# A change to a kernel

A Trainium2 kernel in Tile. Each change is traced through the code before it is run; then its result is given, and at the end why.

## The inputs

From the reference program:

~~~python
D_MODEL = 1024
BATCH = 1
SEQ = 2048
DEPTH = 1
CHUNK = 64
D_MIX = D_MODEL
D_MLSTM = D_MIX // 2
D_S5 = D_MIX - D_MLSTM
MLSTM_HEADS = 4
MLSTM_HEAD_DIM = D_MLSTM // MLSTM_HEADS
CONV_WIDTH = 4
S5_GROUP = 16
S5_GROUPS = D_S5 // S5_GROUP
S5_STATE = 64
PLE_DIM = 256
N_EXPERT_GROUPS = 4
EXPERTS_PER_GROUP = 8
N_EXPERTS = N_EXPERT_GROUPS * EXPERTS_PER_GROUP
TOP_K = 2
D_EXPERT = D_MODEL // 2
MOE_BLOCK = 128
D_IN = 3 * D_MLSTM + 2 * MLSTM_HEADS + D_S5
DEEPNORM_ALPHA = (2 * DEPTH) ** 0.25
DEEPNORM_BETA = (8 * DEPTH) ** -0.25
EPS = 1e-5
kernel_name = 'hybrid_mlstm_s5_hmoe_deepnorm'
_first_inputs = setup_inputs
_narrow_inputs = setup_inputs
~~~

The reference program's inputs, by name, type and shape:

~~~text
x: float32 [1, 2048, 1024]
p: float32 [1, 1, 2048, 256]
w_in: float32 [1, 1024, 2056]
conv_w: float32 [1, 4, 512]
conv_b: float32 [1, 512]
w_q: float32 [1, 4, 128, 128]
w_k: float32 [1, 4, 128, 128]
b_i: float32 [1, 4]
b_f: float32 [1, 4]
mh_g: float32 [1, 512]
lam_re: float32 [1, 32, 64]
lam_im: float32 [1, 32, 64]
log_dt: float32 [1, 32]
b_re: float32 [1, 32, 64, 16]
b_im: float32 [1, 32, 64, 16]
c_re: float32 [1, 32, 16, 64]
c_im: float32 [1, 32, 16, 64]
d_skip: float32 [1, 32, 16]
w_glu: float32 [1, 512, 512]
b_glu: float32 [1, 512]
s5_g: float32 [1, 512]
w_out: float32 [1, 1024, 1024]
ln1_g: float32 [1, 1024]
ln1_b: float32 [1, 1024]
w_grp: float32 [1, 1024, 4]
b_grp: float32 [1, 4]
w_rt: float32 [1, 1024, 32]
b_rt: float32 [1, 32]
w_eg: float32 [1, 32, 1024, 512]
w_eu: float32 [1, 32, 1024, 512]
w_ed: float32 [1, 32, 512, 1024]
ln2_g: float32 [1, 1024]
ln2_b: float32 [1, 1024]
w_pg: float32 [1, 1024, 1024]
b_pg: float32 [1, 1024]
w_pp: float32 [1, 256, 1024]
ple_g: float32 [1, 1024]
~~~

## The kernel

This version passes the check below. Parts that the changes do not touch are left out, as marked.

~~~python
from contextlib import ExitStack
import concourse.bass as bass
import concourse.tile as tile
from concourse import mybir
from concourse._compat import with_exitstack
F32 = mybir.dt.float32
F32R = mybir.dt.float32r
BF16 = mybir.dt.bfloat16
FP16 = mybir.dt.float16
I32 = mybir.dt.int32
AF = mybir.ActivationFunctionType
OP = mybir.AluOpType
AX = mybir.AxisListType
PSUM = bass.MemoryType.PSUM
DRAM = bass.MemoryType.DRAM
S = 2048
D = 1024
DM = 512
H = 4
DH = 128
NT = 16
E = 32
ALPHA = 2.0 ** 0.25
EPS = 1e-5
PI = 3.141592653589793
class K:
    pass
def psum(k, ctx, **bufs):
    k.pb = bufs
    k.psp = ctx.enter_context(k.tc.tile_pool(name="ps", bufs=1, reuse_waits="tile", space=PSUM))
def ptile(k, tag, shape):
    return k.psp.tile(shape, F32, name=tag, tag=tag, bufs=k.pb[tag])
def split(nc, k, hi, lo, src):
    nc.scalar.activation(hi, src, AF.Copy)
    nc.vector.tensor_tensor(lo, src, hi.bitcast(F32), OP.subtract)
def mm3(nc, ps, l, r, start, stop):
    nc.tensor.matmul(ps, lhsT=l[0], rhs=r[0], start=start, stop=False)
    nc.tensor.matmul(ps, lhsT=l[0], rhs=r[1], start=False, stop=False)
    nc.tensor.matmul(ps, lhsT=l[1], rhs=r[0], start=False, stop=stop)
def bcast_row(ap, n, parts=128):
    return bass.AP(tensor=ap.tensor, offset=ap.offset, ap=[[0, parts], [1, n]])
def weight_units(k, src, kcs, n, per, gain=None):
    nc = k.nc
    units = []
    for u in range(0, kcs, per):
        raw = k.sb.tile([128, per, n], F32, name="wraw", tag="R", bufs=2)
        w = k.sb.tile([128, 2, per, n], F32R, name="wsp", tag="H", bufs=4)
        units.append((raw, w, u))
    def emit():
        for raw, w, u in units:
            nc.sync.dma_start(raw, src[:, u:u + per, :])
            for j in range(per):
                if gain is None:
                    split(nc, k, w[:, 0, j], w[:, 1, j], raw[:, j])
                else:
                    gc = gain[:, u + j:u + j + 1]
                    nc.scalar.activation(w[:, 0, j], raw[:, j], AF.Copy, scale=gc)
                    nc.vector.scalar_tensor_tensor(w[:, 1, j], raw[:, j], gc, w[:, 0, j].bitcast(F32),
                                                   OP.mult, OP.subtract)
                yield
    def get(kc, a=0, b=n):
        w = units[kc // per][1]
        return w[:, 0, kc % per, a:b], w[:, 1, kc % per, a:b]
    return get, emit()
def drain(g):
    for _ in g:
        pass
def step(g, n=1):
    for _ in range(n):
        if next(g, StopIteration) is StopIteration:
            return False
    return True
def load_x(k, src, t):
    nc = k.nc
    raw = k.s5.tile([128, 8, 128], F32, name="xraw", tag="xrw", bufs=2)
    nc.sync.dma_start(raw, src[t])
    xs = k.s5.tile([128, 2, 8, 128], F32R, name="xsp", tag="xs", bufs=2)
    split(nc, k, xs[:, 0], xs[:, 1], raw)
    return xs
def proj_tile(k, xs, getw, pieces):
    nc = k.nc
    out = []
    for a, b in pieces:
        ps = ptile(k, "mm", [128, 512])
        for kc in range(8):
            mm3(nc, ps[:, 0:b - a], (xs[:, 0, kc], xs[:, 1, kc]), getw(kc, a, b), kc == 0, kc == 7)
        out.append(ps[:, 0:b - a])
    return out
def cmul(nc, eng, o_r, o_i, a_r, a_i, b_r, b_i, t):
    eng.tensor_tensor(t[0], a_r, b_r, OP.mult)
    eng.tensor_tensor(t[1], a_i, b_i, OP.mult)
    eng.tensor_tensor(t[2], a_r, b_i, OP.mult)
    eng.tensor_tensor(t[3], a_i, b_r, OP.mult)
    eng.tensor_tensor(o_r, t[0], t[1], OP.subtract)
    eng.tensor_tensor(o_i, t[2], t[3], OP.add)
def s5_prepare(k, ins):
    nc, sb = k.nc, k.s5
    v = nc.vector
    def small(name, n=16):
        return sb.tile([128, n], F32, name=name, bufs=1)
    prm = sb.tile([128, 3, 16], F32, name="s5prm", bufs=1)
    nc.scalar.dma_start(prm, ins["s5prm"])
    bre = sb.tile([128, 2, 16, 16], F32, name="s5b", bufs=1)
    nc.scalar.dma_start(bre, ins["s5b"])
    cre = k.s5c = sb.tile([128, 2, 16, 16], F32, name="s5c", bufs=1)
    nc.scalar.dma_start(cre, ins["s5c"])
    dcol = k.s5d = sb.tile([32, 16], F32, name="s5d", bufs=1)
    nc.scalar.dma_start(dcol, ins["s5d"])
    eye = k.s5eye = sb.tile([32, 16], F32, name="s5eye", bufs=1)
# ... lines 110 to 129 left out
    cs = sb.tile([128, 2, 16], F32, name="cs", bufs=1)
# ... lines 131 to 136 left out
    P = k.s5P = sb.tile([128, 2, 16, 17], F32, name="s5P", bufs=1)
    tmp = [sb.tile([128, 16, 8], F32, name=f"ptmp{i}", bufs=1) for i in range(4)]
# ... lines 139 to 149 left out
    for j in range(4):
        n = sb.tile([128, 2, 16], F32, name=f"cs{j}", bufs=1)
# ... lines 152 to 178 left out
    bb = k.s5bb = sb.tile([128, 2, 16, 16], F32, name="s5bb", bufs=1)
    t4 = [sb.tile([128, 16, 16], F32, name=f"btmp{i}", bufs=1) for i in range(4)]
    crb, cib = (a.unsqueeze(2).to_broadcast([128, 16, 16]) for a in (cr, ci))
    cmul(nc, v, bb[:, 0], bb[:, 1], crb, cib, bre[:, 0], bre[:, 1], t4)
    blk = k.s5blk = sb.tile([128, 2, 16, 32], F32, name="s5blk", bufs=1)
    v.memset(blk, 0.0)
    for g in range(2):
        pp = slice(64 * g, 64 * g + 64)
        v.tensor_copy(blk[pp, 0, :, 16 * g:16 * g + 16], bb[pp, 0])
        v.tensor_scalar(blk[pp, 1, :, 16 * g:16 * g + 16], bb[pp, 1], -1.0, None, OP.mult)
    yield
    ph = k.s5ph = sb.tile([128, 2, 16, 128], F32, name="s5ph", bufs=1)
# ... lines 191 to 195 left out
    while n < 127:
        m = min(n, 127 - n)
        if n == 1:
            t = [sb.tile([128, 16, 64], F32, name=f"pht{i}", tag="T4", bufs=8) for i in range(4)]
# ... lines 200 to 205 left out
def s5_tables(k, q, T):
    nc, sb = k.nc, k.s5
    pr = slice(2 * q, 2 * q + 2)
    P, bb, cc = k.s5P, k.s5bb, k.s5c
    shp = [128, 2, 16, 16]
    wt = sb.tile([128, 2, 2, 256], F32, name="wt", tag="T4", bufs=8)
    tmp = [sb.tile([128, 2, 17, 16], F32, name=f"tmp{i}", tag=f"s5tmp{i}", bufs=1) for i in range(4)]
    def pw(c, a, b):
        return P[:, c, pr, a:b].unsqueeze(3).to_broadcast([128, 2, b - a, 16])
    def ch(m, c, n):
        return m[:, c, pr, :].unsqueeze(2).to_broadcast([128, 2, n, 16])
# ... lines 217 to 220 left out
    T.w = sb.tile([128, 2, 2, 2, 128], F32, name="w", tag="T4", bufs=8)
    for a in range(2):
        ps = ptile(k, "tr", [128, 2, 2, 128])
        for kt in range(2):
            for c in range(2):
                nc.tensor.transpose(ps[:, kt, c], wt[:, c, a, 128 * kt:128 * kt + 128], k.ident)
        nc.scalar.activation(T.w[:, a], ps, AF.Copy)
        yield
    T.ca = sb.tile([128, 2, 2, 272], F32, name="ca", tag="T4", bufs=8)
# ... lines 230 to 232 left out
    gs = sb.tile([32, 2, 368], F32, name="gs", bufs=1)
    nc.vector.memset(gs[:, :, 0:112], 0.0)
    ps = ptile(k, "st", [128, 2, 256])
    for a in range(2):
        for c in range(2):
            nc.tensor.matmul(ps[0:32, a], lhsT=k.s5blk[:, c, 2 * q + a], rhs=T.ca[:, c, a, 0:256],
                             start=c == 0, stop=c == 1)
    nc.scalar.activation(gs[:, :, 112:368], ps[0:32], AF.Copy)
    yield
    for a in range(2):
# ... lines 243 to 246 left out
    T.tp = sb.tile([128, 2, 2, 256], F32, name="tp", tag="T4", bufs=8)
# ... lines 248 to 253 left out
def s5_main(k, q, T):
    nc, sb = k.nc, k.s5
    v = nc.vector
    z = sb.tile([128, 16, 64], F32, name="z", tag="T4", bufs=8)
    nc.sync.dma_start(z, k.zd[:, :, 64 * q:64 * q + 64])
    yield
    zg = sb.tile([128, 4, 256], F32, name="zg", tag="T4", bufs=8)
    nc.scalar.activation(zg.rearrange("p g (t c) -> p g t c", c=16),
                         z.rearrange("p t (g c) -> p g t c", c=16), AF.Copy)
    yield
    u = sb.tile([128, 4, 2, 128], F32, name="u", tag="T4", bufs=8)
    for a in range(2):
        ps = ptile(k, "tr", [128, 2, 2, 128])
        for g in range(2):
            for kt in range(2):
                gg = 2 * a + g
                nc.tensor.transpose(ps[:, g, kt], zg[:, gg, 128 * kt:128 * kt + 128], k.ident)
        nc.scalar.activation(u[:, 2 * a:2 * a + 2], ps, AF.Copy)
        yield
    L = sb.tile([128, 2, 2, 128], F32, name="L", bufs=1)
    for a in range(2):
        ps = ptile(k, "st", [128, 2, 128])
        for c in range(2):
            for g in range(2):
# ... lines 278 to 283 left out
    t = [sb.tile([128, 2, 128], F32, name=f"t{i}", bufs=1) for i in range(4)]
    X = sb.tile([128, 2, 2, 128], F32, name="X", bufs=1)
# ... lines 286 to 292 left out
    Y = sb.tile([128, 2, 2, 128], F32, name="Y", bufs=1)
# ... lines 294 to 298 left out
    S_ = sb.tile([128, 2, 2, 128], F32, name="S", bufs=1)
# ... lines 300 to 308 left out
    gy = sb.tile([128, 16, 64], F32, name="gy", tag="T4", bufs=8)
    ps = ptile(k, "yb", [128, 2, 2, 256])
    for a in range(2):
# ... lines 312 to 316 left out
        for c in range(2):
            for g in range(2):
                pp = slice(64 * g, 64 * g + 64)
                nc.tensor.matmul(ps[:, g, a], lhsT=S_[pp, c, a], rhs=T.ca[pp, c, a, 16:272],
                                 start=False, stop=c == 1)
# ... lines 322 to 328 left out
def s5_stream(k, ins):
    for _ in s5_prepare(k, ins):
        yield
    T = [K() for _ in range(8)]
# ... lines 333 to 346 left out
def phase1(k, ins):
    nc = k.nc
    with ExitStack() as ctx:
        psum(k, ctx, mm=2, tr=2, st=2, yb=1)
        k.s5 = ctx.enter_context(k.tc.tile_pool(name="s5", bufs=1, reuse_waits="tile"))
        get_us, ld = weight_units(k, ins["w_us"], 8, 512, 4)
# ... lines 353 to 357 left out
        for t in range(NT):
# ... lines 359 to 364 left out
            zt = k.s5.tile([128, 520], F32, name="ev", tag="ev", bufs=2)
            nc.scalar.activation(zt[:, 0:512], ps, AF.Copy)
            nc.sync.dma_start(k.zd[:, 15 - t, :], zt[:, 0:512])
            for _ in range(2):
                if not k.s5_ready:
                    step(s5)
            if t >= 8:
                step(ld_v)
        while not k.s5_ready:
            step(s5)
        drain(ld_v)
        get_o, ld_o = weight_units(k, ins["w_oif"], 8, 520, 4)
        for t in range(NT):
# ... lines 378 to 380 left out
            vt = k.s5.tile([128, 520], F32, name="ev", tag="ev", bufs=2)
            nc.scalar.activation(vt[:, 0:512], ps, AF.Copy)
            nc.sync.dma_start(k.vod[128 * t:128 * t + 128, 0:512], vt[:, 0:512])
            step(s5, 4)
            step(k.fill)
            if t >= 8:
                step(ld_o)
        drain(ld_o)
        for t in range(NT):
# ... lines 390 to 393 left out
            ot = k.s5.tile([128, 520], F32, name="ev", tag="ev", bufs=2)
            nc.scalar.activation(ot[:, 0:260], p0, AF.Tanh, scale=0.5)
            nc.scalar.activation(ot[:, 260:512], p1[:, 0:252], AF.Tanh, scale=0.5)
            nc.scalar.activation(ot[:, 512:520], p1[:, 252:260], AF.Copy)
            nc.sync.dma_start(k.vod[128 * t:128 * t + 128, 512:1024], ot[:, 0:512])
            nc.vector.tensor_copy(k.gates[:, :, t], ot[:, 512:520].rearrange("p (a h) -> p a h", a=2))
            step(s5, 4)
            step(k.fill)
        drain(s5)
        drain(k.fill)
def glu_pass(k, ins):
    nc, v = k.nc, k.nc.vector
    with ExitStack() as ctx:
        psum(k, ctx, mm=3, tr=3, st=2)
        p = ctx.enter_context(k.tc.tile_pool(name="glu", bufs=1, reuse_waits="tile"))
        get_w, ld = weight_units(k, ins["w_glu"], 4, 512, 4)
        bg = p.tile([128, 512], F32, name="bglu")
        nc.scalar.dma_start(bg, bcast_row(ins["b_glu"], 512))
        drain(ld)
        G, GT = {}, {}
        def load(t):
            G[t] = p.tile([128, 512], F32, name="g", bufs=4)
            nc.sync.dma_start(G[t], k.gyd[128 * t:128 * t + 128])
        def tr(t):
            ps = ptile(k, "tr", [128, 4, 128])
            for c in range(4):
                nc.tensor.transpose(ps[:, c], G[t][:, 128 * c:128 * c + 128], k.ident)
            GT[t] = p.tile([128, 2, 4, 128], F32R, name="gt", bufs=2)
            split(nc, k, GT[t][:, 0], GT[t][:, 1], ps)
        for t in range(3):
            load(t)
        tr(0)
        for t in range(NT):
            if t == 2:
# ... lines 428 to 430 left out
            if t + 1 < NT:
                tr(t + 1)
            ps = ptile(k, "mm", [128, 512])
            for c in range(4):
                mm3(nc, ps, (GT[t][:, 0, c], GT[t][:, 1, c]), get_w(c), c == 0, c == 3)
            zb = p.tile([128, 512], F32, name="zb", bufs=2)
            v.tensor_tensor(zb, ps, bg, OP.add)
            nc.scalar.activation(zb, zb, AF.Tanh, scale=0.5)
            s2 = p.tile([128, 512], F32, name="s2", bufs=2)
            v.scalar_tensor_tensor(s2, zb, 1.0, G[t], OP.add, OP.mult)
            sq = p.tile([128, 2], F32, name="sq", bufs=2)
            nc.scalar.activation(zb, s2, AF.Square, accum_out=sq[:, 0:1])
            v.tensor_scalar(sq[:, 0:1], sq[:, 0:1], 1.0 / 512, 4 * EPS, OP.mult, OP.add)
            nc.gpsimd.tensor_tensor(sq[:, 1:2], sq[:, 0:1], k.mhalf[:, 0:1], OP.pow)
            nc.scalar.activation(s2, s2, AF.Copy, scale=sq[:, 1:2])
            nc.sync.dma_start(k.ysd[128 * t:128 * t + 128], s2)
def gate_prep(k, ins, p):
    nc, v = k.nc, k.nc.vector
    def t(name, shape=(64, 128)):
        return p.tile(list(shape), F32, name=name)
    ps = ptile(k, "tr", [128, 2, 128])
    for c in range(2):
        nc.tensor.transpose(ps[0:64, c], k.gates[:, c].rearrange("p t h -> p (t h)"), k.ident)
    ig, fg, ea, u, l = t("ig"), t("fg"), t("ea"), t("u"), t("l")
    v.tensor_scalar(ig, ps[0:64, 0], k.bif[:, 0:1], None, OP.add)
# ... lines 456 to 476 left out
    v.tensor_tensor_scan(cm, zero, g, -3.0e38, OP.add, OP.max)
    pr = ptile(k, "st", [128, 2, 128])
    nc.tensor.transpose(pr[0:1, 0, 0:64], bc[:, 127:128], k.ident[0:64, 0:64])
    nc.tensor.transpose(pr[0:1, 1, 0:64], cm[:, 127:128], k.ident[0:64, 0:64])
    row = t("row", (1, 3, 17, 4))
    v.memset(row[:, 2, 0], 0.0)
# ... lines 483 to 487 left out
    mrow = row[:, 2, 0:16].rearrange("p a b -> p (a b)")
    pm = ptile(k, "st", [128, 2, 128])
    nc.tensor.matmul(pm[:, 0, 0:64], lhsT=one[0:1, :], rhs=mrow, start=True, stop=True)
    k.mprev = k.const.tile([128, 64], F32, name="mprev")
    v.tensor_copy(k.mprev, pm[:, 0, 0:64])
    pm2 = ptile(k, "st", [128, 2, 128])
    nc.tensor.matmul(pm2[0:64, 0, 0:1], lhsT=mrow, rhs=one[0:1, 0:1], start=True, stop=True)
    mc = t("mc", (64, 1))
# ... lines 496 to 499 left out
    nc.scalar.activation(bc, bc, AF.Exp, scale=-1.0)
    pt = ptile(k, "tr", [128, 2, 128])
    nc.tensor.transpose(pt[:, 0, 0:64], g, k.ident[0:64, 0:64])
    nc.tensor.transpose(pt[:, 1, 0:64], bc, k.ident[0:64, 0:64])
    k.gcol, k.encol = k.const.tile([128, 64], F32, name="gcol"), k.const.tile([128, 64], F32, name="encol")
    v.tensor_copy(k.gcol, pt[:, 0, 0:64])
    v.tensor_copy(k.encol, pt[:, 1, 0:64])
def mlstm_pass(k, ins):
    nc, v = k.nc, k.nc.vector
    with ExitStack() as ctx:
        psum(k, ctx, mm=4, tr=2, yb=1)
        p = ctx.enter_context(k.tc.tile_pool(name="ml", bufs=1, reuse_waits="tile"))
        get_um, ld = weight_units(k, ins["w_um"], 8, 512, 4)
        cw = p.tile([128, 5, 4], F32, name="cw")
        nc.scalar.dma_start(cw, ins["convp"])
        mask = p.tile([128, 128], F32, name="mask")
        nc.scalar.dma_start(mask, ins["c_mask"])
        wqr = p.tile([128, 8, 128], F32, name="wqr", tag="x3r", bufs=2)
        nc.scalar.dma_start(wqr, ins["w_qk"])
        wq = p.tile([128, 2, 8, 128], F32R, name="wq")
        split(nc, k, wq[:, 0], wq[:, 1], wqr)
        X, UM, Q, KT = {}, {}, {}, {}
        def load(g):
            X[g] = p.tile([128, 2, 8, 256], F32R, name="x3", bufs=2)
            for a in range(2):
                raw = p.tile([128, 8, 128], F32, name="x3r", tag="x3r", bufs=2)
                nc.sync.dma_start(raw, ins["xt"][2 * g + a])
                split(nc, k, X[g][:, 0, :, 128 * a:128 * a + 128], X[g][:, 1, :, 128 * a:128 * a + 128], raw)
        load(0)
        drain(ld)
        C = p.tile([128, H, 129], F32, name="C", bufs=2)
        v.memset(C, 0.0)
        VT = [p.tile([128, H, 129], F32, name=f"vt{i}") for i in range(2)]
        for i in range(2):
            v.memset(VT[i][:, :, 128:129], 1.0)
        def proj(g):
            UM[g] = p.tile([128, H, 259], F32, name="um", bufs=2)
            if g == 0:
                v.memset(UM[g][:, :, 0:3], 0.0)
            else:
                v.tensor_copy(UM[g][:, :, 0:3], UM[g - 1][:, :, 256:259])
            acc = p.tile([128, H, 256], F32, name="acc", bufs=1)
            for h in range(H):
                ps = ptile(k, "mm", [128, 512])
                for kc in range(8):
                    wh, wl = get_um(kc, 128 * h, 128 * h + 128)
                    mm3(nc, ps[:, 0:256], (wh, wl), (X[g][:, 0, kc], X[g][:, 1, kc]), kc == 0, kc == 7)
                nc.scalar.activation(UM[g][:, h, 3:259], ps[:, 0:256], AF.Copy)
                v.tensor_scalar(acc[:, h], UM[g][:, h, 3:259], cw[:, 3, h:h + 1], cw[:, 4, h:h + 1], OP.mult, OP.add)
                for j in range(3):
                    v.scalar_tensor_tensor(acc[:, h], UM[g][:, h, j:j + 256], cw[:, j, h:h + 1], acc[:, h],
                                           OP.mult, OP.add)
                yield
            c2 = p.tile([128, H, 256], F32, name="c2", bufs=1)
            nc.scalar.activation(c2, acc, AF.Tanh, scale=0.5)
            v.scalar_tensor_tensor(c2, c2, 1.0, acc, OP.add, OP.mult)
            cs = p.tile([128, 2, H, 256], F32R, name="cs3", bufs=1)
            split(nc, k, cs[:, 0], cs[:, 1], c2)
            yield
            Q[g] = p.tile([128, H, 256], F32, name="qT", bufs=2)
            KT[g] = p.tile([128, H, 256], F32, name="kT", bufs=2)
            for h in range(H):
                for a, dst, sc in ((0, Q[g], 0.5), (1, KT[g], 0.5 * DH ** -0.5)):
                    ps = ptile(k, "mm", [128, 512])
                    mm3(nc, ps[:, 0:256], (wq[:, 0, 4 * a + h], wq[:, 1, 4 * a + h]),
                        (cs[:, 0, h], cs[:, 1, h]), True, True)
                    nc.scalar.activation(dst[:, h], ps[:, 0:256], AF.Copy, scale=sc)
                yield
        def chunk(j):
# ... lines 569 to 574 left out
            th = p.tile([128, 512], F32, name="tho", bufs=2)
            nc.sync.dma_start(th, k.vod[t0:t0 + 128, 512:1024])
            MB = p.tile([128, H, 128], F32, name="MB", bufs=2)
# ... lines 578 to 580 left out
            IB = MB
            Dm = p.tile([128, H, 128], F32, name="Dm", bufs=2)
            nc.gpsimd.tensor_tensor(Dm, MB, mask.unsqueeze(1).to_broadcast([128, H, 128]), OP.add)
            for h in range(H):
                nc.scalar.activation(IB[:, h], MB[:, h], AF.Exp, scale=-1.0, bias=k.mprev[:, 4 * j + h:4 * j + h + 1])
            for h in range(H):
                nc.scalar.activation(Dm[:, h], Dm[:, h], AF.Exp, scale=-1.0, bias=k.gcol[:, 4 * j + h:4 * j + h + 1])
            psS = ptile(k, "tr", [128, H, 128])
            for h in range(H):
                nc.tensor.matmul(psS[:, h], lhsT=kT[:, h], rhs=qT[:, h], start=True, stop=True)
            psK = ptile(k, "tr", [128, H, 128])
            for h in range(H):
                nc.tensor.transpose(psK[:, h], kT[:, h], k.ident)
            yield
            qi = p.tile([128, H, 128], F32, name="qi", bufs=1)
            nc.gpsimd.tensor_tensor(qi, qT, IB, OP.mult)
            P = p.tile([128, H, 128], F32, name="P", bufs=1)
            v.tensor_tensor(P, psS, Dm, OP.mult)
            kn = p.tile([128, H, 128], F32, name="kn", bufs=1)
            for h in range(H):
                nc.scalar.activation(kn[:, h], psK[:, h], AF.Copy, scale=Dm[:, h, 127:128])
            Cs = p.tile([128, H, 129], F32, name="Cs", bufs=1)
            for h in range(H):
                nc.scalar.activation(Cs[:, h], C[:, h], AF.Copy, scale=IB[:, h, 127:128])
            yield
            psA = ptile(k, "yb", [128, H, 256])
# ... lines 607 to 610 left out
            d4 = p.tile([128, 8, H], F32, name="d4", bufs=2)
# ... lines 612 to 615 left out
            t1 = p.tile([128, H, 128], F32, name="t1", bufs=2)
# ... lines 617 to 621 left out
            C = p.tile([128, H, 129], F32, name="C", bufs=2)
            v.tensor_tensor(C, psC[:, :, 0:129], Cs, OP.add)
            yield
            st = p.tile([128, H, 6], F32, name="st6", bufs=2)
            mv = p.tile([128, H, 2], F32, name="mv", bufs=2)
            for h in range(H):
                v.bn_stats(st[:, h], t1[:, h])
            for h in range(H):
                v.bn_aggr(mv[:, h], st[:, h])
            v.tensor_tensor(d4[:, 2], mv[:, :, 1], d4[:, 1], OP.mult)
            v.tensor_tensor(d4[:, 2], d4[:, 2], d4[:, 1], OP.mult)
# ... lines 633 to 637 left out
            y = p.tile([128, H, 128], F32, name="y3", bufs=1)
            for h in range(H):
                nc.scalar.activation(y[:, h], t1[:, h], AF.Identity, scale=d4[:, 4, h:h + 1], bias=d4[:, 5, h:h + 1])
            nc.sync.dma_start(k.ymd[t0:t0 + 128], y.rearrange("p h d -> p (h d)"))
            yield
        def chunks(g):
            a, b = chunk(2 * g), chunk(2 * g + 1)
            step(a, 4)
            yield
            for x in (a, b):
                for _ in x:
                    yield
        drain(proj(0))
        for g in range(8):
            if g + 1 < 8:
                load(g + 1)
            gens = [chunks(g)]
            if g + 1 < 8:
                gens.append(proj(g + 1))
            while gens:
                for x in list(gens):
                    if not step(x):
                        gens.remove(x)
def bcast_tile(k, p, src, n, name):
    t = p.tile([128, n], F32, name=name)
    k.nc.scalar.dma_start(t, bcast_row(src, n))
    return t
def layer_norm(k, p, r, g, b, out):
    nc, v = k.nc, k.nc.vector
    st = p.tile([128, 2, 6], F32, name="lnst", bufs=2)
    for i in range(2):
        v.bn_stats(st[:, i], r[:, 512 * i:512 * i + 512])
    m = p.tile([128, 5], F32, name="lnm", bufs=2)
    v.bn_aggr(m[:, 0:2], st)
    v.tensor_scalar(m[:, 2:3], m[:, 1:2], EPS, None, OP.add)
    nc.gpsimd.tensor_tensor(m[:, 3:4], m[:, 2:3], k.mhalf[:, 0:1], OP.pow)
    v.scalar_tensor_tensor(m[:, 4:5], m[:, 0:1], -1.0, m[:, 3:4], OP.mult, OP.mult)
    nc.scalar.activation(r, r, AF.Identity, scale=m[:, 3:4], bias=m[:, 4:5])
    nc.gpsimd.tensor_tensor(r, r, g, OP.mult)
    v.tensor_tensor(out, r, b, OP.add)
def route_consts(k, ins, p):
    nc = k.nc
    k.lg = p.tile([128, NT, 36], F32, name="lg")
    k.oh = p.tile([128, 2, NT, E], BF16, name="oh")
    for n, w in (("rc", 76), ("tokid", NT), ("b128", 16), ("keep", 512), ("iota", 128), ("tri", 128)):
        t = p.tile([128, w], F32, name=n)
        nc.scalar.dma_start(t, ins["c_" + n])
        setattr(k, n, t)
    k.trib = p.tile([128, 128], BF16, name="trib")
    nc.vector.tensor_copy(k.trib, k.tri)
    k.onesb = p.tile([128, 128], BF16, name="onesb")
    nc.vector.memset(k.onesb, 1.0)
    k.ecol = p.tile([E, 1], BF16, name="ecol")
    nc.vector.tensor_copy(k.ecol, k.tokid[0:E, 0:1])
def out_pass(k, ins):
    nc, v = k.nc, k.nc.vector
    with ExitStack() as ctx:
        psum(k, ctx, mm=4, tr=3, st=1)
        p = ctx.enter_context(k.tc.tile_pool(name="op", bufs=1, reuse_waits="tile"))
        route_consts(k, ins, p)
        gain = p.tile([128, 8], F32, name="gain")
        nc.scalar.dma_start(gain, ins["gain"])
        get_w, ld = weight_units(k, ins["w_out"], 8, 1024, 2, gain)
        g1 = bcast_tile(k, p, ins["ln1_g"], 1024, "g1")
        b1 = bcast_tile(k, p, ins["ln1_b"], 1024, "b1")
        br = p.tile([36, 1], F32, name="br")
        nc.scalar.dma_start(br, ins["b_r"])
        wr = p.tile([128, 8, 36], F32, name="wr")
        nc.scalar.dma_start(wr, ins["w_r"])
        M, MT, XN, X1 = {}, {}, {}, {}
        def load(t):
            M[t] = p.tile([128, 1024], F32, name="mix", tag="mix", bufs=2)
            nc.sync.dma_start(M[t][:, 0:512], k.ymd[128 * t:128 * t + 128])
            nc.sync.dma_start(M[t][:, 512:1024], k.ysd[128 * t:128 * t + 128])
            XN[t] = p.tile([128, 1024], F32, name="xn", bufs=2)
            nc.sync.dma_start(XN[t], ins["x"][128 * t:128 * t + 128])
        def mixt(t):
            MT[t] = p.tile([128, 2, 8, 128], F32R, name="mt", tag="mt", bufs=2)
            for a in range(2):
                ps = ptile(k, "tr", [128, 4, 128])
                for c in range(4):
                    nc.tensor.transpose(ps[:, c], M[t][:, 512 * a + 128 * c:512 * a + 128 * c + 128], k.ident)
                split(nc, k, MT[t][:, 0, 4 * a:4 * a + 4], MT[t][:, 1, 4 * a:4 * a + 4], ps)
        def proj(t):
            r = p.tile([128, 1024], F32, name="r", tag="r", bufs=2)
            for a in range(2):
                ps = ptile(k, "mm", [128, 512])
                for kc in range(8):
                    mm3(nc, ps, (MT[t][:, 0, kc], MT[t][:, 1, kc]), get_w(kc, 512 * a, 512 * a + 512),
                        kc == 0, kc == 7)
                v.scalar_tensor_tensor(r[:, 512 * a:512 * a + 512], XN[t][:, 512 * a:512 * a + 512], ALPHA, ps,
                                       OP.mult, OP.add)
            X1[t] = p.tile([128, 1024], F32, name="x1", bufs=2)
            layer_norm(k, p, r, g1, b1, X1[t])
            nc.sync.dma_start(k.x1d[128 * t:128 * t + 128], X1[t])
        def logits(t):
            xT = p.tile([128, 8, 128], F32, name="x1T", bufs=2)
            for a in range(2):
                ps = ptile(k, "tr", [128, 4, 128])
                for c in range(4):
                    nc.tensor.transpose(ps[:, c], X1[t][:, 512 * a + 128 * c:512 * a + 128 * c + 128], k.ident)
                nc.scalar.activation(xT[:, 4 * a:4 * a + 4], ps, AF.Copy)
            ps = ptile(k, "st", [128, 512])
            for kc in range(8):
                nc.tensor.matmul(ps[0:36, 0:128], lhsT=wr[:, kc], rhs=xT[:, kc], start=kc == 0, stop=kc == 7)
            lt = p.tile([36, 128], F32, name="lgT", bufs=2)
            nc.scalar.activation(lt, ps[0:36, 0:128], AF.Identity, bias=br)
            ps = ptile(k, "tr", [128, 512])
            nc.tensor.transpose(ps[:, 0:36], lt, k.ident[0:36, 0:36])
            v.tensor_copy(k.lg[:, t], ps[:, 0:36])
        load(0)
        load(1)
        drain(ld)
        mixt(0)
        for t in range(NT):
            if t + 2 < NT:
                load(t + 2)
            if t + 1 < NT:
                mixt(t + 1)
            proj(t)
            if t:
                logits(t - 1)
            if t % 4 == 0 and t:
                route(k, p, t - 4, t)
        ple = ple_pass(k, ins, p)
        next(ple)
        logits(NT - 1)
        route(k, p, NT - 4, NT)
        dispatch(k, ins)
        drain(ple)
def route(k, p, a, b):
    nc, v = k.nc, k.nc.vector
    n = b - a
    def t(name, *s):
        return p.tile([128, n, *s], F32, name="rt_" + name, bufs=2)
    def bc(x, m):
        return x.unsqueeze(2).to_broadcast([128, n, m])
    def red(o, i, op):
        v.tensor_reduce(o, i, AX.X, op)
    def first(vals, top, w, m, name):
        s = t(name + "s", m)
        v.tensor_tensor(s, vals, bc(top, m), OP.is_equal)
        v.tensor_tensor(s, s, w.unsqueeze(1).to_broadcast([128, n, m]), OP.mult)
        r = t(name + "r")
        red(r, s, OP.max)
        o = t(name + "o", m)
        v.tensor_tensor(o, s, bc(r, m), OP.is_equal)
        return o
    w4, w8 = k.rc[:, 0:4], k.rc[:, 4:12]
    gl = k.lg[:, a:b, 0:4]
    mx, e = t("mx"), t("e", 4)
    red(mx, gl, OP.max)
    v.tensor_tensor(e, gl, bc(mx, 4), OP.subtract)
    nc.scalar.activation(e, e, AF.Exp)
    se, me = t("se"), t("me")
    red(se, e, OP.add)
    red(me, e, OP.max)
    og = first(e, me, w4, 4, "g")
    v.reciprocal(se, se)
    v.tensor_tensor(me, me, se, OP.mult)
    pr = t("pr", 4, 8)
    v.tensor_tensor(pr, k.lg[:, a:b, 4:36].rearrange("p n (g j) -> p n g j", g=4),
                    og.unsqueeze(3).to_broadcast([128, n, 4, 8]), OP.mult)
    ei = t("ei", 8)
    red(ei, pr.rearrange("p n g j -> p n j g"), OP.add)
    m1, m2 = t("m1"), t("m2")
    red(m1, ei, OP.max)
    o1 = first(ei, m1, w8, 8, "a")
    v.scalar_tensor_tensor(ei, o1, -3.0e38, ei, OP.mult, OP.add)
    red(m2, ei, OP.max)
    o2 = first(ei, m2, w8, 8, "b")
    v.tensor_tensor(m2, m2, m1, OP.subtract)
    nc.scalar.activation(m2, m2, AF.Exp)
    v.tensor_scalar(m1, m2, 1.0, None, OP.add)
    v.reciprocal(m1, m1)
    v.tensor_tensor(k.ew[:, 0, a:b], me, m1, OP.mult)
    v.tensor_tensor(k.ew[:, 1, a:b], k.ew[:, 0, a:b], m2, OP.mult)
    for i, o in enumerate((o1, o2)):
        v.tensor_tensor(k.oh[:, i, a:b].rearrange("p n (g j) -> p n g j", g=4),
                        og.unsqueeze(3).to_broadcast([128, n, 4, 8]),
                        o.unsqueeze(2).to_broadcast([128, n, 4, 8]), OP.mult)
CAP3, CAP2 = 4, 14
NSTAT = E + CAP2 + CAP3
NOVF = 26
NB = NSTAT + NOVF
def dispatch(k, ins):
    nc, v = k.nc, k.nc.vector
    with ExitStack() as ctx:
        p = ctx.enter_context(k.tc.tile_pool(name="dp", bufs=1, reuse_waits="tile"))
        def t(name, *s, dt=F32):
            return p.tile(list(s), dt, name="dp_" + name)
        ohs = t("ohs", 128, NT, E, dt=BF16)
        v.tensor_tensor(ohs, k.oh[:, 0], k.oh[:, 1], OP.add)
        flat = ohs.rearrange("p t e -> p (t e)")
        psT = ptile(k, "mm", [128, 512])
        nc.tensor.matmul(psT, lhsT=k.onesb, rhs=flat, start=True, stop=True)
        psL = ptile(k, "mm", [128, 512])
        nc.tensor.matmul(psL, lhsT=k.trib, rhs=flat, start=True, stop=True)
        tot = t("tot", 128, E, NT)
# ... lines 837 to 842 left out
        v.scalar_tensor_tensor(key, cnt, float(E), k.rc[:, 12:44], OP.mult, OP.add)
        pst = ptile(k, "st", [128, 512])
        nc.tensor.transpose(pst[0:E, 0:128], key, k.ident)
        kc = t("kc", E, 1)
        v.tensor_copy(kc, pst[0:E, 0:1])
        lt = t("lt", E, E, dt=BF16)
        v.tensor_scalar(lt, key[0:E], kc, None, OP.is_lt)
        gt = t("gt", E, E)
        v.tensor_scalar(gt, key[0:E], kc, None, OP.is_gt)
        pc = t("pc", E, 1)
        v.tensor_reduce(pc, gt, AX.X, OP.add)
        psp = ptile(k, "st", [128, 512])
        nc.tensor.matmul(psp[:, 0:E], lhsT=k.onesb[0:E], rhs=lt, start=True, stop=True)
        ohp = t("ohp", E, E, dt=BF16)
        v.tensor_scalar(ohp, k.iota[0:E, 0:E], pc, None, OP.is_equal)
        pse = ptile(k, "tr", [128, 512])
        nc.tensor.matmul(pse[0:1, 0:E], lhsT=k.ecol, rhs=ohp, start=True, stop=True)
        v.tensor_copy(k.eid[:, 0:E], pse[0:1, 0:E])
# ... lines 861 to 879 left out
        v.tensor_copy(ob[:, 1], oi)
        pso = ptile(k, "st", [128, 512])
        for i in range(2):
            nc.tensor.transpose(pso[0:E, 128 * i:128 * i + 128], ob[:, i], k.ident)
        oc = t("oc", E, 2)
        v.tensor_copy(oc, pso[0:E, 0:256:128])
        m0, m1 = t("m0", E, E), t("m1", E, E, dt=BF16)
        v.tensor_scalar(m0, k.iota[0:E, 0:E], oc[:, 0:1], None, OP.is_ge)
        v.scalar_tensor_tensor(m1, k.iota[0:E, 0:E], oc[:, 1:2], m0, OP.is_lt, OP.mult)
        psv = ptile(k, "tr", [128, 512])
        nc.tensor.matmul(psv[0:1, 0:E], lhsT=k.ecol, rhs=m1, start=True, stop=True)
        v.tensor_copy(k.eid[:, E:2 * E], psv[0:1, 0:E])
# ... lines 892 to 899 left out
        def bt(x):
            return x.unsqueeze(1).to_broadcast([128, NT, E])
        V = t("V", 128, NT, E)
# ... lines 903 to 915 left out
        v.scalar_tensor_tensor(rf, gf, -128.0, de, OP.mult, OP.add)
        psi = ptile(k, "mm", [128, 512])
        for i in range(2):
            for tt in range(NT):
                o1 = p.tile([128, 128], FP16, name="o1", bufs=3)
                v.tensor_scalar(o1, k.iota, rf[:, i, tt:tt + 1], None, OP.is_equal)
                o2 = p.tile([128, NB], FP16, name="o2", bufs=3)
# ... lines 923 to 925 left out
EUNITS = [("g", 0), ("g", 1), ("u", 0), ("u", 1), ("d", 0), ("d", 1)]
RING = 8
def expert_src(k, ins, reg, name, half):
    if name == "d":
        w = ins["w_ed"][bass.ds(reg, 1), 256 * half:256 * half + 256]
    else:
        w = ins["w_eg" if name == "g" else "w_eu"][bass.ds(reg, 1), 512 * half:512 * half + 512]
    return w.rearrange("o (k p) n -> p (o k) n", p=128)
def unit_tiles(k, name):
    shape = [2, 1024] if name == "d" else [4, 512]
    raw = k.hp.tile([128] + shape, F32, name="eraw", tag="R", bufs=3)
    w = k.hp.tile([128, 2] + shape, F32R, name="ew", tag="H", bufs=RING)
    return raw, w
def unit_get(units, name, kc, a, b):
    per = 2 if name == "d" else 4
    w = units[name, kc // per]
    return w[:, 0, kc % per, a:b], w[:, 1, kc % per, a:b]
def split_unit(k, w, raw, pool=False):
    nc = k.nc
    nc.scalar.activation(w[:, 0], raw, AF.Copy)
    eng = nc.gpsimd if pool else nc.vector
    eng.tensor_tensor(w[:, 1], raw, w[:, 0].bitcast(F32), OP.subtract)
class Block:
    def __init__(self, k, idx, units, dst):
        self.k, self.idx, self.units, self.dst = k, idx, units, dst
    def gather(self):
        k = self.k
        self.x = k.mp.tile([128, 1024], F32, name="xg", bufs=2)
        k.nc.gpsimd.indirect_dma_start(out=self.x, out_offset=None, in_=k.x1d,
                                       in_offset=bass.IndirectOffsetOnAxis(ap=self.idx, axis=0))
    def tr(self):
        k = self.k
        self.xt = k.mp.tile([128, 2, 8, 128], F32R, name="xt", bufs=2)
        transpose8(k, self.x, self.xt)
    def up(self, name):
        k = self.k
        ps = ptile(k, "mm", [128, 512])
        for kc in range(8):
            mm3(k.nc, ps, (self.xt[:, 0, kc], self.xt[:, 1, kc]), unit_get(self.units, name, kc, 0, 512),
                kc == 0, kc == 7)
        if name == "g":
            self.h = k.mp.tile([128, 512], F32, name="h", bufs=2)
            k.nc.scalar.activation(self.h, ps, AF.Silu)
        else:
            k.nc.vector.tensor_tensor(self.h, self.h, ps, OP.mult)
    def ht(self):
        k = self.k
        self.hT = k.mp.tile([128, 2, 4, 128], F32R, name="hT", bufs=2)
        ps = ptile(k, "tr", [128, 4, 128])
        for c in range(4):
            k.nc.tensor.transpose(ps[:, c], self.h[:, 128 * c:128 * c + 128], k.ident)
        split(k.nc, k, self.hT[:, 0], self.hT[:, 1], ps)
    def down(self):
        k = self.k
        y = k.mp.tile([128, 1024], F32, name="y", bufs=2)
        for a in range(2):
            ps = ptile(k, "yo", [128, 512])
            for kc in range(4):
                mm3(k.nc, ps, (self.hT[:, 0, kc], self.hT[:, 1, kc]),
                    unit_get(self.units, "d", kc, 512 * a, 512 * a + 512), kc == 0, kc == 3)
            k.nc.scalar.activation(y[:, 512 * a:512 * a + 512], ps, AF.Copy)
        k.nc.scalar.dma_start(self.dst, y)
def transpose8(k, x, xt):
    for a in range(2):
        ps = ptile(k, "tr", [128, 4, 128])
        for c in range(4):
            k.nc.tensor.transpose(ps[:, c], x[:, 512 * a + 128 * c:512 * a + 128 * c + 128], k.ident)
        split(k.nc, k, xt[:, 0, 4 * a:4 * a + 4], xt[:, 1, 4 * a:4 * a + 4], ps)
def overflow(k, ins):
# ... lines 995 to 997 left out
    with k.tc.For_i(0, n, 1) as i:
# ... lines 999 to 1005 left out
        ic = k.mp.tile([128, 1], I32, name="ic")
        nc.vector.tensor_copy(ic, k.idx[:, bass.ds(i + NSTAT, 1)])
        b = Block(k, ic, units, rows[bass.ds(i + NSTAT, 1)].rearrange("o p n -> p (o n)"))
        b.gather()
        b.tr()
        b.up("g")
        b.up("u")
        b.ht()
        b.down()
def ple_pass(k, ins, p):
    nc = k.nc
    raw = k.sb.tile([128, 2, 1024], F32, name="wraw", tag="R", bufs=2)
    nc.sync.dma_start(raw, ins["w_pp"])
    w = p.tile([128, 2, 2, 1024], F32R, name="wpp")
    split(nc, k, w[:, 0], w[:, 1], raw)
    P = []
    def load(g):
        r = p.tile([128, 4, 2, 128], F32, name="pr", tag="mix", bufs=2)
        nc.sync.dma_start(r, ins["pt"][4 * g:4 * g + 4].rearrange("t p k n -> p t k n"))
        P.append(p.tile([128, 2, 4, 2, 128], F32R, name="pt", tag="mt", bufs=2))
        split(nc, k, P[g][:, 0], P[g][:, 1], r)
    load(0)
    load(1)
    yield
    for t in range(NT):
        o = p.tile([128, 1024], F32, name="po", tag="r", bufs=2)
        g, j = t // 4, t % 4
        for a in range(2):
            ps = ptile(k, "mm", [128, 512])
            sl = slice(512 * a, 512 * a + 512)
            for kc in range(2):
                mm3(nc, ps, (P[g][:, 0, j, kc], P[g][:, 1, j, kc]), (w[:, 0, kc, sl], w[:, 1, kc, sl]),
                    kc == 0, kc == 1)
            nc.scalar.activation(o[:, sl], ps, AF.Copy)
        nc.scalar.dma_start(k.pled[128 * t:128 * t + 128], o)
        if j == 3 and g + 2 < 4:
            load(g + 2)
def experts(k, ins):
    nc = k.nc
    caps = [3] * CAP3 + [2] * (CAP2 - CAP3) + [1] * (E - CAP2)
    base = [sum(caps[:i]) for i in range(E)]
    order = []
    for i in range(CAP2):
        order += [i, CAP2 + i]
    order += list(range(2 * CAP2, E))
    overflow(k, ins)
    seq = []
    for p in order:
        u = {}
        for name, half in EUNITS:
            seq.append((p, name, half, u))
    units = {p: seq[6 * i][3] for i, p in enumerate(order)}
    raws, done = {}, 0
    regs = {}
    def issue(i):
        if i >= len(seq) or i in raws:
            return
        p, name, half, u = seq[i]
        if p not in regs:
            regs[p] = nc.sync.value_load(k.eid[0:1, p:p + 1], min_val=0, max_val=E - 1)
        raw = k.hp.tile([128, 2, 1024] if name == "d" else [128, 4, 512], F32, name="eraw", tag="R", bufs=3)
        nc.sync.dma_start(raw, expert_src(k, ins, regs[p], name, half))
        raws[i] = raw
    alive = [0]
    def wstep(n=1):
        nonlocal done
        for _ in range(n):
# ... lines 1073 to 1077 left out
            w = k.hp.tile([128, 2, 2, 1024] if name == "d" else [128, 2, 4, 512], F32R, name="ew", tag="H",
# ... lines 1079 to 1093 left out
    wstep(6)
    blocks[0].tr()
    wstep(2)
    for b in range(n + 1):
# ... lines 1098 to 1104 left out
        if b + 1 < n:
            blocks[b + 1].tr()
        if b < n:
            blocks[b].up("u")
# ... lines 1109 to 1118 left out
def final(k, ins, out):
    nc, v = k.nc, k.nc.vector
    with ExitStack() as ctx:
        psum(k, ctx, mm=4, tr=4)
        p = ctx.enter_context(k.tc.tile_pool(name="fin", bufs=1, reuse_waits="tile"))
        W = []
# ... lines 1125 to 1132 left out
        gp = bcast_tile(k, p, ins["ple_g"], 1024, "gp")
        Y, XN, PL, X2, XT = {}, {}, {}, {}, {}
        def load(t):
            yy = k.hp.tile([128, 2, 1024], F32, name="yy", tag="R", bufs=3)
            Y[t] = [yy[:, 0], yy[:, 1]]
            for i in range(2):
                y = Y[t][i]
                nc.gpsimd.indirect_dma_start(out=y, out_offset=None, in_=k.yb,
                                             in_offset=bass.IndirectOffsetOnAxis(ap=k.dest[:, i, t:t + 1], axis=0))
            XN[t] = p.tile([128, 1024], F32, name="xn", bufs=2)
            nc.sync.dma_start(XN[t], k.x1d[128 * t:128 * t + 128])
        def ln(t):
            y0, y1 = Y[t]
            nc.scalar.activation(y0, y0, AF.Copy, scale=k.ew[:, 0, t:t + 1])
            v.scalar_tensor_tensor(y0, y1, k.ew[:, 1, t:t + 1], y0, OP.mult, OP.add)
            v.scalar_tensor_tensor(y0, XN[t], ALPHA, y0, OP.mult, OP.add)
            X2[t] = p.tile([128, 1024], F32, name="x2", bufs=3)
            layer_norm(k, p, y0, g2, b2, X2[t])
        def tr(t):
            XT[t] = k.hp.tile([128, 2, 8, 128], F32R, name="xt2", tag="H", bufs=RING)
            transpose8(k, X2[t], XT[t])
        def gate(t):
            pl = p.tile([128, 1024], F32, name="pl", bufs=2)
            nc.sync.dma_start(pl, k.pled[128 * t:128 * t + 128])
            gt = p.tile([128, 1024], F32, name="gt", bufs=2)
            sq = p.tile([128, 2], F32, name="sq", bufs=2)
# ... lines 1159 to 1162 left out
            for a in range(2):
                ps = ptile(k, "mm", [128, 512])
                for kc in range(8):
                    w = W[kc // 2]
                    sl = slice(512 * a, 512 * a + 512)
                    mm3(nc, ps, (XT[t][:, 0, kc], XT[t][:, 1, kc]), (w[:, 0, kc % 2, sl], w[:, 1, kc % 2, sl]),
                        kc == 0, kc == 7)
                v.tensor_tensor(gt[:, sl], ps, bp[:, sl], OP.add)
            nc.scalar.activation(gt, gt, AF.Sigmoid)
            v.scalar_tensor_tensor(gt, pl, sq[:, 1:2], gt, OP.mult, OP.mult)
# ... lines 1173 to 1178 left out
        ln(1)
        tr(0)
        for t in range(NT):
            if t + 3 < NT:
                load(t + 3)
            if t + 1 < NT:
                tr(t + 1)
            if t + 2 < NT:
                ln(t + 2)
            gate(t)
def build(tc, ins, outs, dbg=()):
# ... lines 1190 to 1192 left out
    with ExitStack() as ctx:
        k.const = ctx.enter_context(tc.tile_pool(name="const", bufs=1, reuse_waits="tile"))
        k.dr = ctx.enter_context(tc.tile_pool(name="dr", bufs=1, reuse_waits="tile", space=DRAM))
        k.ident = k.const.tile([128, 128], F32, name="ident")
        nc.scalar.dma_start(k.ident, ins["c_ident"])
        k.bif = k.const.tile([64, 2], F32, name="bif")
        nc.scalar.dma_start(k.bif, ins["bif"])
        k.zd = k.dr.tile([128, 16, 512], F32, name="zd")
        k.gd = k.dr.tile([8, 2, 2, 16, 368], F32, name="gd")
        k.gyd = k.dr.tile([S, 512], F32, name="gyd")
        k.vod = k.dr.tile([S, 1024], F32, name="vod")
        with ExitStack() as c1:
            k.sb = c1.enter_context(tc.tile_pool(name="sb", bufs=1, reuse_waits="tile"))
            k.gates = k.const.tile([128, 2, NT, 4], F32, name="gates")
            k.ysd = k.dr.tile([S, 512], F32, name="ysd")
            k.ymd = k.dr.tile([S, 512], F32, name="ymd")
            k.md = k.dr.tile([64, 128], F32, name="md")
            k.mhalf = k.const.tile([128, 16], F32, name="mhalf")
            nc.vector.memset(k.mhalf, -0.5)
            k.yb = k.dr.tile([NB * 128, D], F32, name="yb")
            zero = k.const.tile([128, 1, 128], F32, name="zero")
            nc.vector.memset(zero, 0.0)
            def fill():
                for g in range(NOVF):
                    r = k.yb[128 * (NSTAT + g):128 * (NSTAT + g) + 128]
                    nc.sync.dma_start(r.rearrange("p (a n) -> p a n", a=8), zero.to_broadcast([128, 8, 128]))
                    yield
# ... lines 1220 to 1223 left out
            k.pled = k.dr.tile([S, D], F32, name="pled")
            k.x1d = k.dr.tile([S, D], F32, name="x1d")
            cst = k.const
            k.ew = cst.tile([128, 2, NT], F32, name="ew")
            k.dest = cst.tile([128, 2, NT], I32, name="dest")
            k.idx = cst.tile([128, NB], I32, name="idx")
            k.eid = cst.tile([1, 2 * E], I32, name="eid")
            k.nov = cst.tile([1, 1], I32, name="nov")
            out_pass(k, ins)
        with ExitStack() as c2:
            k.hp = c2.enter_context(tc.tile_pool(name="hp", bufs=1, reuse_waits="tile"))
            with ExitStack() as c3:
                k.mp = c3.enter_context(tc.tile_pool(name="mp", bufs=1, reuse_waits="tile"))
                psum(k, c3, mm=3, tr=3, yo=2)
                experts(k, ins)
            final(k, ins, outs["out"])
        for name in dbg:
            nc.sync.dma_start(outs["d_" + name], getattr(k, name))
def layout(d):
# ... lines 1243 to 1246 left out
    def kp(w):
        return c(w.reshape(-1, 128, w.shape[-1]).transpose(1, 0, 2))
# ... lines 1249 to 1256 left out
    def pl(m):
        return m.reshape(16, 128, *m.shape[2:]).swapaxes(0, 1)
# ... lines 1259 to 1263 left out
    a["bif"] = c(np.tile(np.stack([d["b_i"][0], d["b_f"][0]], 1), (16, 1)))
# ... lines 1265 to 1276 left out
    a["c_rc"] = c(np.tile(rc, (128, 1)))
    a["c_tokid"] = (np.arange(NT)[None, :] * 128 + np.arange(128)[:, None]).astype(f)
    a["c_b128"] = c(np.tile(np.arange(16) * 128, (128, 1)).astype(f))
    a["c_keep"] = c(np.tile((np.arange(512) % NT != 0), (128, 1)).astype(f))
    a["c_iota"] = c(np.tile(np.arange(128), (128, 1)).astype(f))
# ... lines 1282 to 1289 left out
    a["c_eye32"] = c(np.tile(np.eye(16, dtype=np.float32), (2, 1)))
    return a
_INS = ["x", "p", "w_in", "conv_w", "conv_b", "w_q", "w_k", "b_i", "b_f", "mh_g", "lam_re", "lam_im", "log_dt",
        "b_re", "b_im", "c_re", "c_im", "d_skip", "w_glu", "b_glu", "s5_g", "w_out", "ln1_g", "ln1_b",
        "w_grp", "b_grp", "w_rt", "b_rt", "w_eg", "w_eu", "w_ed", "ln2_g", "ln2_b", "w_pg", "b_pg", "w_pp", "ple_g"]
def kernel(**inputs):
# ... lines 1296 to 1300 left out
    ins = {n[3:]: nc.dram_tensor(n, a.shape, mybir.dt.from_np(a.dtype), kind="ExternalInput").ap()
           for n, a in arrays.items()}
    out = nc.dram_tensor("out_0", (S, D), F32, kind="ExternalOutput").ap()
# ... lines 1304 to 1308 left out
~~~

## The check

Each version is built for the chip and then run in the instruction-level simulator with its race detector on. The run must end, and the outputs must be finite and agree with the reference within bounds. A version can fail by a data race, a semaphore race, a deadlock, NaN or inf, wrong values, a read of memory that it has not written, or a refusal by the build. The simulator fills memory that was never written with NaN and refuses most reads of bytes that still belong to an earlier tile. Tile gives a tile its slot at its first write; tiles of one tag take their slots in the order in which the code first writes them, while other ready work may be reordered; a deadlock over slots is found when the kernel is built.

## Change 1, to the kernel above

~~~diff
--- before.py
+++ after.py
@@ -718,33 +718,38 @@
                 for c in range(4):
                     nc.tensor.transpose(ps[:, c], M[t][:, 512 * a + 128 * c:512 * a + 128 * c + 128], k.ident)
                 split(nc, k, MT[t][:, 0, 4 * a:4 * a + 4], MT[t][:, 1, 4 * a:4 * a + 4], ps)
-        def proj(t):
-            r = p.tile([128, 1024], F32, name="r", tag="r", bufs=2)
-            for a in range(2):
-                ps = ptile(k, "mm", [128, 512])
-                for kc in range(8):
-                    mm3(nc, ps, (MT[t][:, 0, kc], MT[t][:, 1, kc]), get_w(kc, 512 * a, 512 * a + 512),
-                        kc == 0, kc == 7)
-                v.scalar_tensor_tensor(r[:, 512 * a:512 * a + 512], XN[t][:, 512 * a:512 * a + 512], ALPHA, ps,
-                                       OP.mult, OP.add)
-            X1[t] = p.tile([128, 1024], F32, name="x1", bufs=2)
-            layer_norm(k, p, r, g1, b1, X1[t])
-            nc.sync.dma_start(k.x1d[128 * t:128 * t + 128], X1[t])
-        def logits(t):
-            xT = p.tile([128, 8, 128], F32, name="x1T", bufs=2)
+        R, XT, LT = {}, {}, {}
+        def proj(t, a):
+            if a == 0:
+                R[t] = p.tile([128, 1024], F32, name="r", tag="r", bufs=2)
+            sl = slice(512 * a, 512 * a + 512)
+            ps = ptile(k, "mm", [128, 512])
+            for kc in range(8):
+                mm3(nc, ps, (MT[t][:, 0, kc], MT[t][:, 1, kc]), get_w(kc, 512 * a, 512 * a + 512), kc == 0, kc == 7)
+            v.scalar_tensor_tensor(R[t][:, sl], XN[t][:, sl], ALPHA, ps, OP.mult, OP.add)
+            if a == 1:
+                X1[t] = p.tile([128, 1024], F32, name="x1", bufs=2)
+                layer_norm(k, p, R[t], g1, b1, X1[t])
+                nc.sync.dma_start(k.x1d[128 * t:128 * t + 128], X1[t])
+        def xtr(t):
+            XT[t] = p.tile([128, 8, 128], F32, name="x1T", bufs=2)
             for a in range(2):
                 ps = ptile(k, "tr", [128, 4, 128])
                 for c in range(4):
                     nc.tensor.transpose(ps[:, c], X1[t][:, 512 * a + 128 * c:512 * a + 128 * c + 128], k.ident)
-                nc.scalar.activation(xT[:, 4 * a:4 * a + 4], ps, AF.Copy)
+                nc.scalar.activation(XT[t][:, 4 * a:4 * a + 4], ps, AF.Copy)
+        def logits(t):
             ps = ptile(k, "st", [128, 512])
             for kc in range(8):
-                nc.tensor.matmul(ps[0:36, 0:128], lhsT=wr[:, kc], rhs=xT[:, kc], start=kc == 0, stop=kc == 7)
-            lt = p.tile([36, 128], F32, name="lgT", bufs=2)
-            nc.scalar.activation(lt, ps[0:36, 0:128], AF.Identity, bias=br)
-            ps = ptile(k, "tr", [128, 512])
-            nc.tensor.transpose(ps[:, 0:36], lt, k.ident[0:36, 0:36])
-            v.tensor_copy(k.lg[:, t], ps[:, 0:36])
+                nc.tensor.matmul(ps[0:36, 0:128], lhsT=wr[:, kc], rhs=XT[t][:, kc], start=kc == 0, stop=kc == 7)
+            LT[t] = p.tile([36, 128], F32, name="lgT", bufs=4)
+            nc.scalar.activation(LT[t], ps[0:36, 0:128], AF.Identity, bias=br)
+        def router(a):
+            ps = ptile(k, "st", [128, 4, 128])
+            for j in range(4):
+                nc.tensor.transpose(ps[:, j, 0:36], LT[a + j], k.ident[0:36, 0:36])
+            v.tensor_copy(k.lg[:, a:a + 4], ps[:, :, 0:36])
+            route(k, p, a, a + 4)
         load(0)
         load(1)
         drain(ld)
@@ -754,15 +759,19 @@
                 load(t + 2)
             if t + 1 < NT:
                 mixt(t + 1)
-            proj(t)
+            proj(t, 0)
+            if t:
+                xtr(t - 1)
+            proj(t, 1)
             if t:
                 logits(t - 1)
-            if t % 4 == 0 and t:
-                route(k, p, t - 4, t)
+            if t % 4 == 1 and t > 4:
+                router(t - 5)
         ple = ple_pass(k, ins, p)
         next(ple)
+        xtr(NT - 1)
         logits(NT - 1)
-        route(k, p, NT - 4, NT)
+        router(NT - 4)
         dispatch(k, ins)
         drain(ple)
 def route(k, p, a, b):
~~~

### Trace

1. The diff, hunk by hunk.
 - Hunk 1a: `proj(t)` becomes `proj(t, a)`. `r` moves into dict `R`, same tag `r`, bufs 2. Each call takes one `mm` PSUM tile. The `x1` tile, layer norm and store to `k.x1d` run only for `a == 1`.
 - Hunk 1b: the transposes of `X1[t]` move into `xtr(t)`. The result lives in dict `XT`, name `x1T`, bufs 2, using PSUM tag `tr`.
 - Hunk 1c: `logits(t)` keeps the eight matmuls into an `st` tile and the `AF.Identity` activation into `lgT`, now kept in `LT[t]` with bufs 4 instead of 2. The transpose back and the copy to `k.lg` leave it.
 - Hunk 1d: the new `router(a)` takes one `st` tile `[128, 4, 128]`, transposes four `LT` tiles into it, copies to `k.lg[:, a:a + 4]` and calls `route`.
 - Hunk 2: the loop order becomes `proj(t, 0)`, `xtr(t - 1)`, `proj(t, 1)`, `logits(t - 1)`, then `router(t - 5)` if `t % 4 == 1 and t > 4`. The tail calls `xtr`, `logits`, `router(NT - 4)`.

2. Split `proj`. At t=0, `proj(0, 0)` makes `R[0]`, takes an `mm` tile and writes columns 0:512. `proj(0, 1)` finds `R[0]` in the dict and writes 512:1024. `layer_norm` then reads all 1024 columns, both halves written. At t=7 and t=15 the same holds. `MT[t]` was written by `mixt(t)` one trip earlier and `XN[t]` by `load(t)` two trips earlier. `mm` has 4 slots, and each tile is freed by its own `scalar_tensor_tensor`, which waits only on `R[t]`, `XN[t]` and the matmuls. Values match the old expression, and nothing is missing here.

3. `xtr(t - 1)` between the two halves. Can X1 slots block? `X1` has bufs 2. At trip t, `xtr(t - 1)` reads `X1[t - 1]` before `proj(t, 1)` allocates `X1[t]`, and `X1[t]` needs the slot of `X1[t - 2]`, whose readers were its store and `xtr(t - 2)` in trip t-1. Both precede it, so no later instruction is needed. `XT` with bufs 2: `XT[t - 1]` takes the slot of `XT[t - 3]`, last read by `logits(t - 3)` in trip t-2. Closed by `logits(t - 1)` being called once per trip with exactly one `XT`.

4. `tr` order. Trip t writes two `tr` tiles in `mixt(t + 1)`, then two in `xtr(t - 1)`. Three slots rotate, and each tile is released by its own copies: `split(nc, k, MT[t]...)` or the activation into `XT[t]`. The `MT[t + 1]` slot needs `MT[t - 1]`, read by `proj(t - 1, 0)` and `proj(t - 1, 1)`, both earlier. No cycle among these.

5. Operands of `router`. `LT[a + j]` is `[36, 128]` F32 in SBUF. The transpose output `ps[:, j, 0:36]` is 128 partitions by 36 columns, with `k.ident[0:36, 0:36]` as before. The tile is 4 x 128 x 4 = 2048 bytes, which is one bank. Could four transposes in one bank disturb each other's `has_written` bits? The Trainium skill's PSUM page says the clearing touches bits and not data, and that several transposes packed into one bank are fine because nothing accumulates. `ps[:, :, 0:36]` is `[128, 4, 36]` and `k.lg[:, a:a + 4]` is `[128, 4, 36]`. VectorE may read PSUM and writes SBUF. Legal.

6. Coverage of `k.lg`. `router` runs at t = 5, 9, 13 with a = 0, 4, 8, then at the tail with a = 12. Rows 0 to 15 are all covered before `dispatch`. At t=5, `LT[0]` to `LT[3]` exist under those names, as `logits(0)` to `logits(3)` ran at t = 1 to 4. Names and first writes are in order.

7. Slots of `lgT`, run by hand. Bufs is 4.
 - t=1: `logits(0)`, `LT[0]` takes slot 0.
 - t=2: `LT[1]`, slot 1. t=3: `LT[2]`, slot 2. t=4: `LT[3]`, slot 3. No `router` has run, since `t % 4 == 1 and t > 4` is false at t=1 and at 2, 3, 4.
 - t=5: `logits(4)` is called first, by `if t: logits(t - 1)`. Its activation `nc.scalar.activation(LT[t], ps[0:36, 0:128], ...)` is the first write of a fifth `lgT` tile.
 - Only after it does the code reach `router(0)`, whose transposes are the sole readers of `LT[0]` to `LT[3]`.
 Five tiles are thus live in code order with four slots. Does that alone stop the build? Not necessarily: other ready work may be reordered, so the transposes of `router(0)` might be scheduled ahead of the activation that writes `LT[4]`, provided their own output has a slot. That output has to be checked.

8. Slots of `st`. `psum(k, ctx, mm=4, tr=3, st=1)` gives tag `st` one slot. Both `ps = ptile(k, "st", [128, 512])` in `logits` and `ps = ptile(k, "st", [128, 4, 128])` in `router` use it. At t=5:
 - `logits(4)` writes its `st` tile with the matmul at `kc == 0`. Its tile is first written in code order before `router(0)`'s tile, and tiles of one tag keep that order, so the `router` tile cannot take the slot ahead of it.
 - The `logits(4)` tile is released only after its last reader, the activation into `LT[4]`.
 - That activation needs an `lgT` slot: all four belong to `LT[0]` to `LT[3]`, each released only after its transpose in `router(0)`.
 - Those transposes write `router(0)`'s `st` tile, which needs the one slot held by `logits(4)`.
 The chain closes on itself: activation of `LT[4]`, then release of `LT[0]`, then transpose of `LT[0]`, then slot `st`, then activation of `LT[4]`.

9. Can anything break the cycle? The old transpose in `logits` went to a `tr` tile and read `lt` at once; that path is gone. `LT[t]` tiles share one tag through `name="lgT"`, the same naming by which `XN[t]` and `X1[t]` rotate. No other instruction reads `LT[0]`, so no earlier release exists. Work from `ple_pass` and `dispatch` comes later and frees neither `lgT` nor the held `st` slot. The wait is therefore met on every schedule.

10. Remaining places. At the tail, `LT[12]` to `LT[15]` would be four tiles followed by `router(12)`, which fits. At t=9 and t=13 the same five-tile pattern as at t=5 would return. SBUF growth is two extra `lgT` slots of 512 bytes per partition, small. `layer_norm` and the `k.x1d` stores are unaltered in order. No left-out line lies inside `out_pass`.

11. Weighing. Shapes, names, values and ordering hold in the other places. The single fault is the closed wait among one `st` slot and four `lgT` slots at t=5, certain because the tag order fixes which `st` tile comes first. It arises while slots are assigned, so it would be met when the kernel is built, before any value exists. The forecast is a deadlock reported by the build.

Verdict before the run: it deadlocks (chance of passing: 3 in 100).

### Result

The version deadlocked.

~~~text
DeadlockException: Deadlock detected!
Tile st_7651 (needed by I-7652, InstMatmult from kernel.py::750) is waiting for a slot of tag 'st' (without tag= or offset=, a tile's tag is its name) of pool 'ps' (bufs=1); all of that tag's slots are held by st_7640.
Tile lgT_7649 (needed by I-7650, InstActivation from kernel.py::746) is waiting for a slot of tag 'lgT' (without tag= or offset=, a tile's tag is its name) of pool 'op' (bufs=4); all of that tag's slots are held by lgT_7209, lgT_7319, lgT_7429, lgT_7539.
Tile x1T_7973 (needed by I-7979, InstActivation from kernel.py::740) is waiting for a slot of tag 'x1T' (without tag= or offset=, a tile's tag is its name) of pool 'op' (bufs=2); all of that tag's slots are held by x1T_7753, x1T_7863.
Tile mix_8311 (needed by I-8312, InstDMACopy from kernel.py::710) is waiting for a slot of tag 'mix' (without tag= or offset=, a tile's tag is its name) of pool 'op' (bufs=2); all of that tag's slots are held by mix_8036, mix_8201.
Tile tr_8090 (needed by I-8091, InstMatmult from kernel.py::739) is waiting for a slot of tag 'tr' (without tag= or offset=, a tile's tag is its name) of pool 'ps' (bufs=3); all of that tag's slots are held by tr_7974, tr_7980, tr_8084.
Tile xn_8314 (needed by I-8315, InstDMACopy from kernel.py::713) is waiting for a slot of tag 'xn' (without tag= or offset=, a tile's tag is its name) of pool 'op' (bufs=2); all of that tag's slots are held by xn_8039, xn_8204.
Tile x1_8287 (needed by I-8298, InstTensorTensor from kernel.py::677) is waiting for a slot of tag 'x1' (without tag= or offset=, a tile's tag is its name) of pool 'op' (bufs=2); all of that tag's slots are held by x1_8012, x1_8122.
If the tiles on a line above must be live at the same time, raise bufs= for their tag or give some of them another tag.
  line 1313, in kernel: with tile.TileContext(nc) as tc:
~~~

## Trying a fix

Step 8 found this: `st_7651` waits for the one `st` slot, held by `st_7640`, while `lgT_7649` waits for the four `lgT` slots. A repair must put `router(t - 5)` ahead of `logits(t - 1)`; unlike a fifth slot, that needs no SBUF.

~~~diff
--- before.py
+++ after.py
@@ -764,8 +764,8 @@
                 xtr(t - 1)
             proj(t, 1)
+            if t % 4 == 1 and t > 4:
+                router(t - 5)
             if t:
                 logits(t - 1)
-            if t % 4 == 1 and t > 4:
-                router(t - 5)
         ple = ple_pass(k, ins, p)
         next(ple)
~~~

At t=5 the `router(0)` tile takes `st` after `logits(3)` and frees `LT[0]` to `LT[3]` before `LT[4]` is written; t=9 and t=13 repeat this, and the tail fits. At most four `lgT` tiles live at once. The remaining risk is space: two `lgT` slots of 512 bytes more than before change 1, beside the `dp` pool. The four transposes in one bank accumulate nothing, so a pass is likely. Chance of passing: 91 in 100.

The patched version passed the check.

The run confirms that with `router(t - 5)` ahead of `logits(t - 1)` the build finds slots and the outputs agree; the patched version was not run on a chip. The patch cures the fault and keeps the batched `router`. It gives up `logits(t - 1)` going first: at t = 5, 9 and 13 its matmuls wait for the copy that frees `st`. "A repair must put" is too strong: `bufs=5` for `lgT` would also break the cycle.

## Why change 1 failed

The deciding rule is from the check's text: tiles of one tag are first written in code order, so the `st` tile of `router(0)` cannot be taken ahead of that of `logits(4)`. In the kernel before the change `lt` was transposed at once, inside the same `logits` call, into a `tr` tile. The build stops while instructions are being ordered, so no program exists and nothing reaches a chip.

The trace in hindsight. Steps 7 and 8 decided it: five `lgT` tiles against four slots, then the single `st` slot that prevents `router(0)` from running ahead. The result settles the question of step 7, whether reordering could rescue the build: it could not. Step 10 holds as well: the five-tile pattern would return at t = 9 and 13, and the tail has four. The packed `st` transposes of step 5 also stand in the patched version, which supports their values in the simulator. No deciding step rested on left-out lines.

To carry over. When a change delays a tile's only reader to a batched step, count the tiles written up to that step in code order, including one written just before it, and check whether the batch needs a slot of another tag that cannot be freed until the last of those tiles is written.
